# A change to a kernel

A Trainium2 kernel in raw Bass. Each change is traced through the code before it is run; then its result is given, and at the end why.

## The inputs

From the reference program:

~~~python
D_MODEL = 1024
BATCH = 1
SEQ = 512
DEPTH = 1
CHUNK = 64
Q_BLOCK = 128
SB_HEADS = 8
SB_HEAD_DIM = 64
SB_WIDTH = SB_HEADS * SB_HEAD_DIM
RET_HEADS = 4
RET_KEY_DIM = 128
RET_VALUE_DIM = 128
RET_QK_WIDTH = RET_HEADS * RET_KEY_DIM
RET_V_WIDTH = RET_HEADS * RET_VALUE_DIM
D_FF = 4 * D_MODEL
RMS_EPS = 1e-6
GN_EPS = 1e-5
ROPE_BASE = 10000.0
SPLIT_SIZES = (SB_WIDTH, SB_WIDTH, SB_WIDTH,
               RET_QK_WIDTH, RET_QK_WIDTH, RET_V_WIDTH, RET_V_WIDTH,
               D_MODEL, D_MODEL)
SPLIT_POINTS = tuple(int(p) for p in np.cumsum(SPLIT_SIZES)[:-1])
W_IN_COLS = int(sum(SPLIT_SIZES))
kernel_name = "sandwich_macaron_stickbreak_retention_hybrid"
_drawn_inputs = setup_inputs
def setup_inputs(seed: int = 0) -> dict:
    key = jax.random.key(seed)
    ks = jax.random.split(key, 20)
    def dense(k, fan_in, fan_out):
        return jax.random.normal(k, (DEPTH, fan_in, fan_out), jnp.float32) * fan_in ** -0.5
    def gain(k):
        return 1.0 + 0.02 * jax.random.normal(k, (DEPTH, D_MODEL), jnp.float32)
    return {
        "x": jax.random.normal(ks[0], (BATCH, SEQ, D_MODEL), jnp.float32),
        "g_ffn1_pre": gain(ks[1]),
        "g_ffn1_post": gain(ks[2]),
        "w_ffn1_gate": dense(ks[3], D_MODEL, D_FF),
        "w_ffn1_up": dense(ks[4], D_MODEL, D_FF),
        "w_ffn1_down": dense(ks[5], D_FF, D_MODEL),
        "g_mix_pre": gain(ks[6]),
        "w_in": dense(ks[7], D_MODEL, W_IN_COLS),
        "w_proj_sb": dense(ks[8], SB_WIDTH, D_MODEL),
        "w_proj_ret": dense(ks[9], RET_V_WIDTH, D_MODEL),
        "w_out": dense(ks[10], D_MODEL, D_MODEL),
        "g_mix_post": gain(ks[11]),
        "g_ffn2_pre": gain(ks[12]),
        "g_ffn2_post": gain(ks[13]),
        "w_ffn2_gate": dense(ks[14], D_MODEL, D_FF),
        "w_ffn2_up": dense(ks[15], D_MODEL, D_FF),
        "w_ffn2_down": dense(ks[16], D_FF, D_MODEL),
    }
def setup_inputs(seed=0):
    import zlib
    import numpy as np
    out = dict(_drawn_inputs(seed))
    spreads = {}
    factors = {'g_ffn1_pre': 2.904,
     'g_ffn1_post': 4.391,
     'g_mix_post': 11.022,
     'g_ffn2_pre': 19.849,
     'g_ffn2_post': 33.831}
    for name, (base, spread) in spreads.items():
        noise = np.random.default_rng([zlib.crc32(name.encode()), seed]).standard_normal(out[name].shape)
        drawn = base * np.exp(spread * noise) if base else spread * noise
        out[name] = __import__('jax').numpy.asarray(drawn.astype(out[name].dtype))
    for name, factor in factors.items():
        out[name] = (out[name] * factor).astype(out[name].dtype)
    return out
~~~

## The kernel

This version passes the check below. Parts that the changes do not touch are left out, as marked.

~~~python
from contextlib import ExitStack
import numpy as np
import concourse.bass as bass
from concourse import mybir
ALU = mybir.AluOpType
ACT = mybir.ActivationFunctionType
F32 = mybir.dt.float32
F32R = mybir.dt.float32r
P = 128
T = 512
D = 1024
KD = D // P
TT = T // P
FF = 4096
NF = FF // P
SBH, SBD = 8, 64
RH, RD = 4, 128
PAIRS = SBH * SBD // P
RMS_EPS, GN_EPS = 1e-6, 1e-5
ARENA = 212832
UNIT = KD * P
SLOTS = 4
AHEAD = 2
HALF = T // 2
KH = KD // 2
PRODUCTS = 7
NG = NF // 2
PE_ORDER = (1, 2, 6, 7, 5, 4, 3)
# ... lines 29 to 32 left out
LEFT = 3
PLACE = {7: 0, 5: 1, 4: 2, 3: 3, 1: 4, 2: 5, 6: 6}
RAW11, RAW21, RAW12, RAW22 = range(4)
FIRST_SPLITS = ((RAW11, 0, UNIT), (RAW21, 0, UNIT // 2), (RAW21, UNIT // 2, UNIT // 2), (RAW12, 0, UNIT // 2),
# ... lines 37 to 83 left out
def schedule_heads():
# ... lines 85 to 115 left out
    lead, last = 2 * KD + 4, per_pair * PAIRS - 6
    need = (len(FILLS) - 1) * KD
    events, at = fill[:lead], lead
# ... lines 119 to 123 left out
        at = upto
    return events
def build(nc, x, gains, w_gate1, w_up1, w_down1, w_in, w_proj_sb, w_proj_ret, w_out,
          w_gate2, w_up2, w_down2, const, decay_t, rope_t, x_mid, out):
    with ExitStack() as ctx:
# ... lines 129 to 131 left out
        def place(name, shape, dt=F32, at=None):
            size = -(-int(np.prod(shape[1:])) * 4 // 32) * 32
            off = top[0] if at is None else at
            if at is None:
                top[0] += size
            assert off + size <= ARENA, (name, off + size)
            return nc.alloc_sbuf_tensor_at(name, shape, dt, offset=base + off), off + size
# ... lines 139 to 145 left out
        x_tok, _ = place("x_tok", [P, TT, D])
        h_at = top[0]
        h_hi, _ = place("h_hi", [P, KD, T], F32R)
        h_lo, _ = place("h_lo", [P, KD, T], F32R)
        w_raw, _ = place("w_raw", [P, SLOTS, UNIT])
        w_hi, w_lo, w_sum = [], [], []
        for i in range(PRODUCTS):
            if i == SLOTS:
                mix_at = top[0]
            w_hi.append(place(f"w_hi{i}", [P, UNIT], F32R)[0])
            w_sum.append(place(f"w_sum{i}", [P, UNIT], at=top[0])[0])
            w_lo.append(place(f"w_lo{i}", [P, UNIT], F32R)[0])
# ... lines 158 to 171 stand in the diff
        s2_hi, e = place("s2_hi", [P, KH, HALF], F32R, at=e)
        s2, _ = place("s2", [P, KH, HALF], at=e)
        s2_lo, e = place("s2_lo", [P, KH, HALF], F32R, at=e)
        s3_hi, e = place("s3_hi", [P, KH, HALF], F32R, at=ea)
# ... lines 176 to 182 stand in the diff
        d_sum, e = place("d_sum", [P, DOWN_UNITS, UNIT], at=h_at)
        d_m1_raw = [place(f"d_m1_raw{i}", [P, UNIT], at=at)[0] for i, at in
                    enumerate((ea + 3 * UNIT * 4, ea, ea + UNIT * 4, 0))]
        d_t1, e = place("d_t1", [P, DOWN_UNITS // 2, UNIT], at=0)
        assert e <= h_at
        l_hi, l_lo, e = [], [], mix_at
        for i in range(LEFT):
            l_hi.append(place(f"l_hi{i}", [P, CHUNKS, HALF], F32R, at=e)[0])
            l_lo.append(place(f"l_lo{i}", [P, CHUNKS, HALF], F32R, at=e + UNIT * 4)[0])
# ... lines 192 to 198 left out
        g_m, e = place("g_m", [P, 2, D], at=act_at + 2 * NG * HALF * 4)
        junk_m, e = place("junk_m", [P, D], at=e)
        quarter = NG * HALF * 4
        g_f, e = place("g_f", [P, 2, D], at=act_at + 4096)
        b22_hi, e = place("b22_hi", [P, UNIT], F32R, at=e)
        a21_hi, e = place("a21_hi", [P, KH, HALF], F32R, at=act_at + quarter + 4096)
# ... lines 205 to 219 left out
        sp, e3 = place("sp", [P, 2, T], at=region)
        wt, e3 = place("wt", [P, 4, T], at=e3)
        gn_t, e3 = place("gn_t", [P, T], at=e3)
        cum_lo, e3 = place("cum_lo", [P, 2, 2, T - P], F32R, at=e3)
        cum, e3 = place("cum", [P, 2, T - P], at=e3)
        assert e3 <= en
        v_sb, e3 = place("v_sb", [P, TT, T], at=en)
        v_r, e3 = place("v_r", [P, TT, T], at=e3)
        qk_hi, e3 = place("qk_hi", [P, 2, 2, T], F32R, at=e3)
        qk_lo, e3 = place("qk_lo", [P, 2, 2, T], F32R, at=e3)
        qk_r, e3 = place("qk_r", [P, 2, T], at=e3)
        g_r, e3 = place("g_r", [P, T], at=e3)
        proj_t, e3 = place("proj_t", [P, T], at=e3)
# ... lines 233 to 244 left out
        ps = ctx.enter_context(nc.psum_tensor("ps", [P, 8, T], F32))
# ... lines 246 to 248 left out
        w_hi_done, w_lo_done, unit_done = sem("w_hi_done"), sem("w_lo_done"), sem("unit_done")
# ... lines 250 to 257 left out
        silu_done, a_done = sem("silu_done"), sem("a_done")
# ... lines 259 to 266 left out
        a1_kept, comb_done, s_hi_done, s_lo_done = sem("a1_kept"), sem("comb_done"), sem("s_hi_done"), sem("s_lo_done")
        t_done, copied, summed = sem("t_done"), sem("copied"), sem("summed")
# ... lines 269 to 292 left out
        def c(col, n=P):
            return cst[:, col:col + n]
# ... lines 295 to 300 left out
        assert o_tiles == score_tiles and s_tiles == sb_tiles
        O_SB, O_RET, FILL = 4, 5, 6
        GATE_BANK = (6, 7)
# ... lines 304 to 310 stand in the diff
            return ((6, 7, 0, 1), (2, 3, 4, 5))[par][j]
        def v_slot(j):
            return j + 1 if j in (4, 5) else j % SLOTS
# ... lines 314 to 319 left out
        def tok(t):
            return slice(t * P, (t + 1) * P)
        def block_of(t, dh):
# ... lines 323 to 328 stand in the diff
            j, half = {1: (0, 1), 7: (0, 0), 6: (0, 0), 4: (1, 0), 5: (0, 1), 2: (1, 1), 3: (0, 0)}[m]
            return act[:, j, half, c * CHUNKS:(c + 1) * CHUNKS, :]
        def t1_at(q):
            return d_t1[:, q, :] if q < DOWN_UNITS // 2 else d_sum[:, q - DOWN_UNITS // 2, :]
        def down_banks(m):
            return {1: (4, 6), 2: (4, 6), 6: (5, 7), 5: (5, 7), 3: (5, 7), 7: (0, 2), 4: (0, 2)}[m]
        def bank_two(first):
# ... lines 336 to 342 stand in the diff
        @block.sync
        def _(sp_eng):
            def load(u, slot, src, cols=UNIT):
# ... lines 346 to 354 left out
            def ffn_loads(fi, u0, wg, wu, wd, x_src):
                ud = u0 + PRODUCTS * NG
                def block(slot, p):
                    w = wg if slot in (RAW11, RAW21) else wu
                    d0 = 0 if slot in (RAW11, RAW12) else KH
                    return w.rearrange("(k p) c -> p k c", p=P)[:, d0:d0 + KH, bass.ts(p, 2 * P)]
                def fetch(slot, src, used=None):
                    if used is not None:
# ... lines 363 to 393 left out
                sp_eng.wait_ge(comb_done, 8 * fi + 8)
                m1_load(0)
                sp_eng.wait_ge(unit_done, ud - PRODUCTS + PE_ORDER.index(2) + 1)
# ... lines 397 to 400 left out
                sp_eng.wait_ge(unit_done, ud - PRODUCTS + PE_ORDER.index(7) + 1)
                m1_load(1)
                m1_load(2)
                sp_eng.wait_ge(unit_done, ud - PRODUCTS + PE_ORDER.index(5) + 1)
# ... lines 405 to 476 left out
        def _(pe):
            def evacuated(f):
                kind, p = FILLS[f]
                if kind in ("q", "k"):
                    pe.wait_ge(q_lo_done, 2 * p + "qk".index(kind) + 1)
                elif kind in ("qr", "kr"):
                    pe.wait_ge(rope_mul, 3 * (2 * p + ("qr", "kr").index(kind)) + 3)
                else:
                    pe.wait_ge(g_copied, p + 1)
            def bank_read(i):
                tile = score_tiles[i]
                if tile[1] < 2:
                    pe.wait_ge(w_raw_done, sb_tiles.index(tile) + 1)
                else:
                    pe.wait_ge(w_ret, ret_tiles.index(tile) + 1)
            def product(bank, w_at, src_hi, src_lo, first, last, out_cols=slice(0, T)):
                (slot, col) = w_at
                wh, wl = w_hi[slot][:, col:col + P], w_lo[slot][:, col:col + P]
# ... lines 495 to 497 left out
            def row_product(bank, s_hi, s_lo, slot, col, first, last):
                wh, wl = w_hi[slot][:, col:col + T], w_lo[slot][:, col:col + T]
                pe.matmul(ps[:, bank, :], s_hi, wh, start=first, stop=False)
                pe.matmul(ps[:, bank, :], s_hi, wl, start=False, stop=False)
                return pe.matmul(ps[:, bank, :], s_lo, wh, start=False, stop=last)
            def unit(u, slot, bank, hi, lo, nk=KD):
                pe.wait_ge(w_lo_done, u + 1)
                for k in range(nk):
                    last = product(bank, (slot, k * P), hi[:, k, :], lo[:, k, :], k == 0, k == nk - 1)
                last.then_inc(unit_done, 1)
            def transposed(n, t):
                pe.wait_ge(xn_done, TT * n + t + 1)
                for k in range(KD):
                    mm = pe.transpose(ps[:, 2 * t + k // 4, tok(k % 4)], XN[n][:, t % 2, k * P:(k + 1) * P],
                                      c(IDENT))
                mm.then_inc(xt_done, 1)
            def blocks(bank, weights, hi, lo, first, last):
                for f in range(2):
                    o = ps[:, bank, f * HALF:(f + 1) * HALF]
                    for k in range(KH):
                        col = (2 * k + f) * P
                        wh, wl = weights[0][:, col:col + P], weights[1][:, col:col + P]
                        pe.matmul(o, wh, hi[:, k, :], start=first and f == 0 and k == 0, stop=False,
                                  skip_group_check=True)
                        pe.matmul(o, wh, lo[:, k, :], start=False, stop=False, skip_group_check=True)
                        mm = pe.matmul(o, wl, hi[:, k, :], start=False, stop=last and k == KH - 1,
                                       skip_group_check=True)
# ... lines 525 to 535 stand in the diff
                    if d == 0:
                        pe.wait_ge(h_lo_done, 2 * TT * fi + 2)
                        pe.wait_ge(a1_kept, 2 * fi + 1)
                elif d == 0:
                    pe.wait_ge(h_lo_done, 2 * TT * fi + TT)
                mm = blocks(B_GATE[half], FIRST_AT[(RAW11, RAW21)[d]], *((A11, A12), (A21, A22))[half][d], d == 0, d == 1)
                if half == 0 or d == 1:
                    mm.then_inc(unit_done, 1)
            def first_up(fi, u0, half, d):
                if half == 0:
                    pe.wait_ge(w_lo_done, u0 + (5, 7)[d])
                    if d == 0:
                        pe.wait_ge(a1_kept, 2 * fi + 2)
# ... lines 549 to 555 stand in the diff
                    pe.wait_ge(silu_done, 2 * NG * fi + 2)
                else:
                    pe.wait_ge(a_done, p * 2 + (b0 - 2))
# ... lines 559 to 570 stand in the diff
                if second:
# ... lines 572 to 589 stand in the diff
            def up_rest(fi, u0):
                for d in range(2):
                    first_gate(fi, u0, 1, d)
# ... lines 593 to 595 left out
                with pe.Fori(1, NG // 2) as turn:
# ... lines 597 to 599 left out
            def down_unit(fi, ud, u, tiles=(0, 1), last=False):
                ph, q = divmod(u, DOWN_UNITS)
                m, n = DOWN_ORDER[ph], u // 2
                wh, wl, lh, ll = w_hi[u % SLOTS], w_lo[u % SLOTS], l_hi[n % LEFT], l_lo[n % LEFT]
                first = m in (1, 7, 6) and q == 0
                for g in range(2):
                    cols = slice(g * T, (g + 1) * T)
                    for tile in tiles:
                        o, at = ps[:, down_banks(m)[tile], :], slice(tile * P, (tile + 1) * P)
                        sh, sl = lh[:, 2 * (q % 2) + g, at], ll[:, 2 * (q % 2) + g, at]
                        pe.matmul(o, sh, wh[:, cols], start=first and g == 0, stop=False, skip_group_check=True)
                        pe.matmul(o, sh, wl[:, cols], start=False, stop=False, skip_group_check=True)
                        mm = pe.matmul(o, sl, wh[:, cols], start=False, stop=last and g == 1, skip_group_check=True)
                return mm
            def down(fi, u0, between):
                ud = u0 + PRODUCTS * NG
# ... lines 616 to 622 stand in the diff
                            pe.wait_ge(d_copied, 2 * fi + 2)
                        elif m == 5:
                            pe.wait_ge(d_summed, 4 * fi + 2)
                        elif m == 2:
                            pe.wait_ge(d_copied, 2 * fi + 1)
                        elif m == 3:
                            pe.wait_ge(d_summed, 4 * fi + 4)
                    pe.wait_ge(l_lo_done, PRODUCTS * CHUNKS * fi + n + 1)
                    if n < PRODUCTS * CHUNKS - 1:
                        for u in (2 * n, 2 * n + 1):
                            pe.wait_ge(w_lo_done, ud + u + 1)
                            down_unit(fi, ud, u, last=m in (3, 4) and u % DOWN_UNITS == DOWN_UNITS - 1
                                      ).then_inc(unit_done, 1)
                    else:
                        for tile in range(2):
                            for u in (2 * n, 2 * n + 1):
                                if tile == 0:
                                    pe.wait_ge(w_lo_done, ud + u + 1)
                                mm = down_unit(fi, ud, u, (tile,), u == 2 * n + 1)
                                if tile == 1:
                                    mm.then_inc(unit_done, 1)
                            if tile == 0:
                                mm.then_inc(y_half, 1)
# ... lines 646 to 660 left out
            def values_sb(t):
                pe.wait_ge(h_lo_done, TT + t + 1)
                for j in range(4):
# ... lines 664 to 666 left out
                    for kk in range(2):
                        k = 2 * j + kk
                        mm = row_product(2 * t, h_hi[:, k, tok(t)], h_lo[:, k, tok(t)], u % SLOTS, kk * T,
                                         k == 0, k == KD - 1)
                    if t == TT - 1:
                        mm.then_inc(unit_done, 1)
                if t < TT - 1:
                    mm.then_inc(v_ready, 1)
            def values_r(j, tiles, last):
                u = U_V + 4 + j
                pe.wait_ge(w_lo_done, u + 1)
                for kk in range(2):
                    k = 2 * j + kk
                    for t in tiles:
                        mm = row_product(2 * t + 1, h_hi[:, k, tok(t)], h_lo[:, k, tok(t)], v_slot(4 + j), kk * T,
# ... lines 682 to 701 left out
            for ev in events:
                if ev[0] == "mm":
# ... lines 704 to 713 left out
                    mm = product(FILL + f % 2, (u % SLOTS, k * P), h_hi[:, k, :], h_lo[:, k, :],
# ... lines 715 to 717 left out
                elif ev[0] == "z":
                    p, hh, b = ev[1]
                    W = T - b * P
# ... lines 721 to 725 left out
                    if hh == 0:
# ... lines 727 to 729 left out
                        for k_part, q_part, turn in ((qk_hi, qk_hi, 0), (qk_hi, qk_lo, 1), (qk_lo, qk_hi, 2)):
                            for h2 in range(2):
                                r = slice(h2 * SBD, (h2 + 1) * SBD)
                                mm = pe.matmul(ps[:, (nz + h2) % 4, 0:W], k_part[r, p % 2, 1, keys],
# ... lines 734 to 742 left out
                elif ev[0] == "s":
                    p, hh, b = ev[1]
                    W = T - b * P
                    zi = score_tiles.index(ev[1])
                    pe.wait_ge(sp_hi_done, ns + 1)
                    pe.matmul(ps[:, zi % 4, 0:W], tri[:, 0:P], sp_hi[:, hh, 0:W], start=False, stop=True,
                              skip_group_check=True)
                    pe.wait_ge(sp_lo_done, ns + 1)
                    mm = pe.matmul(ps[:, zi % 4, 0:W], tri[:, 0:P], sp_lo[:, hh, 0:W], start=False, stop=True,
                                   skip_group_check=True)
# ... lines 753 to 761 left out
                elif ev[0] == "o":
                    p, hh, b = ev[1]
                    W = T - b * P
# ... lines 765 to 813 left out
            for k in range(KD - LAST):
                pe.wait_ge(w_lo_done, U_OUT + k + 1)
                pe.wait_ge(m_lo_done, k + 1)
                for t in (3, 0, 1, 2):
# ... lines 818 to 822 left out
                    for dh in range(2):
                        mm = out_part(k, t, dh)
                mm.then_inc(unit_done, 1)
            def last_out(t, halves=(0, 1)):
                if halves == (0, 1):
                    for k in range(KD - LAST, KD):
# ... lines 829 to 831 left out
                        for dh in halves:
                            mm = out_part(k, t, dh)
                    mm.then_inc(y_ready, 1)
                    return
                for k in range(KD - LAST, KD):
                    mm = out_part(k, t, halves[0])
# ... lines 838 to 855 left out
        def _(act_eng):
# ... lines 857 to 868 left out
            def y_spread(n, t, last_unit=None):
# ... lines 870 to 878 left out
                first = n != 1 and t >= 2
# ... lines 880 to 901 left out
            def stream_hi(n, t):
# ... lines 903 to 907 left out
                else:
# ... lines 909 to 912 left out
                    act_eng.activation(a22_hi[:, :, tok(t - 2)], block_of(t, 1), ACT.Copy).then_inc(h_hi_done, 1)
# ... lines 914 to 917 left out
            def comb_hi(fi, m):
                hi, whole = {6: (s2_hi, s2), 7: (s3_hi, s3), 5: (s1_hi, s1), 3: (s4_hi, s4)}[m]
                act_eng.wait_ge(comb_done, 8 * fi + {7: 5, 6: 6, 3: 7, 5: 8}[m])
                act_eng.activation(hi[:, :, :], whole[:, :, :], ACT.Copy).then_inc(s_hi_done, 1)
            def weights_hi(fi, u0, p, m):
                slot = PLACE[m]
                if m in (1, 2, 3):
# ... lines 925 to 927 left out
                    act_eng.activation(w_hi[slot][:, :], w_raw[:, raw, :], ACT.Copy).then_inc(w_hi_done, 1)
                else:
                    sum_made(fi, p, m)
                    act_eng.activation(w_hi[slot][:, :], w_sum[slot][:, :], ACT.Copy).then_inc(w_hi_done, 1)
            def return_wait(u0, p, m):
                if isinstance(p, int) and p == 1:
                    wait(act_eng, unit_done, u0 + FIRST_FREE.get(m, PLACE[m] + 1 - SLOTS))
                else:
                    act_eng.wait_ge(unit_done, p * PRODUCTS + (u0 + PE_ORDER.index(m) + 1 - PRODUCTS))
            def sum_made(fi, p, m):
                act_eng.wait_ge(t_done, p * 4 + (fi * N_T + T_ORDER.index(m) - 3))
            def first_hi(fi, u0, i):
                raw, c0, cols = FIRST_SPLITS[i]
# ... lines 941 to 945 left out
                act_eng.activation(FIRST_AT[raw][0][:, c0:c0 + cols], w_raw[:, raw, c0:c0 + cols], ACT.Copy
                                   ).then_inc(w_hi_done, 1)
            def first_silu(fi, u0, half):
                act_eng.wait_ge(unit_done, u0 + (2, 5)[half])
                act_eng.activation(act[:, :, half, 0, :], bank_cols(B_GATE[half]), ACT.Silu
                                   ).then_inc(silu_done, 1)
# ... lines 952 to 982 stand in the diff
                    if last:
                        chunk_hi(fi, ud, 0)
                    else:
                        weights_hi(fi, u0, p + 1, 2)
                    keep_m7(fi, u0, p)
                    if last:
                        unit_hi(fi, ud, 0)
                        chunk_hi(fi, ud, 1)
                        unit_hi(fi, ud, 1)
# ... lines 992 to 998 stand in the diff
                comb_hi(fi, 5)
                comb_hi(fi, 3)
                first_silu(fi, u0, 1)
# ... lines 1002 to 1006 left out
                with act_eng.Fori(1, NG // 2 - 1) as turn:
# ... lines 1008 to 1010 left out
                turn_of(NG - 2, 0)
                turn_of(NG - 1, 1, True)
                for n in range(1, PRODUCTS * CHUNKS):
# ... lines 1014 to 1025 left out
                    if n == 5:
                        act_eng.wait_ge(unit_done, ud + DOWN_UNITS)
                        act_eng.activation(d_m1[:, :, :], bank_two(4), ACT.Copy).then_inc(d_copied, 1)
                    if n == 9:
                        act_eng.wait_ge(unit_done, ud + 2 * DOWN_UNITS)
                        act_eng.activation(d_m7[:, :, :], bank_two(0), ACT.Copy).then_inc(d_copied, 1)
                    between(n)
            def chunk_hi(fi, ud, n):
# ... lines 1034 to 1036 left out
                if m == 1:
                    act_eng.wait_ge(a_done, NF * fi + 2 * CHUNKS * (c + 1))
                elif m in (7, 6, 5, 3):
                    act_eng.wait_ge(f_sum, 16 * fi + CHUNKS * (7, 6, 5, 3).index(m) + c + 1)
                act_eng.activation(l_hi[n % LEFT][:, :, :], left_of(m, c), ACT.Copy).then_inc(l_hi_done, 1)
# ... lines 1042 to 1137 left out
            for ev in events:
# ... lines 1139 to 1152 left out
                elif ev[0] == "z":
                    p, hh, b = ev[1]
                    W = T - b * P
# ... lines 1156 to 1172 left out
                elif ev[0] == "split" and ev[1][1] == 0:
                    b = ev[1][2]
                    W = T - b * P
# ... lines 1176 to 1188 left out
                elif ev[0] == "s":
                    p, hh, b = ev[1]
                    W = T - b * P
# ... lines 1192 to 1261 left out
        def _(dve):
# ... lines 1263 to 1299 left out
            def stream_lo(n, t):
                dve.wait_ge(h_hi_done, TT * n + t + 1)
                if n == 1 or t < 2:
                    hi, lo = (h_hi, h_lo) if n == 1 else (a1_hi, a1_lo)
# ... lines 1304 to 1312 left out
            def stream_sums(n, t):
                made_before = 4 * n + 4 * (t - 2)
                dve.wait_ge(a1_kept, n + t - 1)
                dve.tensor_tensor(half(s3, t), a1[:, 0:KH, tok(t - 2)], block_of(t, 0), ALU.subtract).then_inc(comb_done, 1)
                dve.wait_ge(comb_done, made_before + 1)
                dve.tensor_tensor(half(s2, t), block_of(t, 1), half(s3, t), ALU.subtract).then_inc(comb_done, 1)
                if n:
                    dve.wait_ge(x_left[1], 32)
                dve.wait_ge(comb_done, made_before + 2)
                dve.tensor_tensor(half(s4, t), a1[:, KH:KD, tok(t - 2)], half(s2, t), ALU.subtract).then_inc(comb_done, 1)
                dve.tensor_tensor(half(s1, t), half(s2, t), a1[:, 0:KH, tok(t - 2)], ALU.add).then_inc(comb_done, 1)
            def comb_lo(fi, m):
                dve.wait_ge(s_hi_done, 4 * fi + (6, 7, 5, 3).index(m) + 1)
                hi, lo, whole = {6: (s2_hi, s2_lo, s2), 7: (s3_hi, s3_lo, s3), 5: (s1_hi, s1_lo, s1),
                                 3: (s4_hi, s4_lo, s4)}[m]
                if m in (6, 7):
                    dve.wait_ge(comb_done, 8 * fi + 8)
                dve.tensor_tensor(lo[:, :, :], whole[:, :, :], hi[:, :, :].bitcast(F32), ALU.subtract
                                  ).then_inc(s_lo_done, 1)
            def weights_lo(fi, u0, p, m):
                slot = PLACE[m]
                dve.wait_ge(w_hi_done, p * PRODUCTS + (u0 + SPLIT_ORDER.index(m) + 1))
                if m in (1, 2, 3):
                    whole_w = w_raw[:, {1: RAW11, 2: RAW21, 3: RAW22}[m], :]
                else:
                    if m in (6, 7):
                        dve.wait_ge(t_done, p * 4 + (fi * N_T - {6: 1, 7: 2}[m]))
                    whole_w = w_sum[slot][:, :]
                dve.tensor_tensor(w_lo[slot][:, :], whole_w, w_hi[slot][:, :].bitcast(F32), ALU.subtract
                                  ).then_inc(w_lo_done, 1)
            def first_lo(u0, i):
                raw, c0, cols = FIRST_SPLITS[i]
                hi, lo = FIRST_AT[raw]
# ... lines 1346 to 1348 left out
            def free(u0, p, m):
                if isinstance(p, int) and p == 1:
                    wait(dve, unit_done, u0 + FIRST_FREE.get(m, PLACE[m] + 1 - SLOTS))
                else:
                    dve.wait_ge(unit_done, p * PRODUCTS + (u0 + PE_ORDER.index(m) + 1 - PRODUCTS))
            def sum_t3(fi, u0, p):
# ... lines 1355 to 1357 left out
                dve.tensor_tensor(w_sum[PLACE[7]][:, :], w_raw[:, RAW22, :], w_raw[:, RAW12, :], ALU.subtract
                                  ).then_inc(t_done, 1)
            def sum_t1(fi, u0, p):
                free(u0, p, 5)
                dve.tensor_tensor(w_sum[PLACE[5]][:, :], w_raw[:, RAW12, :], w_raw[:, RAW11, :], ALU.subtract
                                  ).then_inc(t_done, 1)
            def sum_t2(fi, u0, p):
# ... lines 1365 to 1367 left out
                dve.tensor_tensor(w_sum[PLACE[6]][:, :], w_sum[PLACE[7]][:, :],
                                  w_raw[:, RAW11, :], ALU.add).then_inc(t_done, 1)
            def sum_t4(fi, u0, p):
                dve.wait_ge(t_done, p * 4 + (fi * N_T - 2))
                free(u0, p, 4)
# ... lines 1373 to 1399 stand in the diff
                dve.wait_ge(unit_done, u0 + (4, 7)[half])
# ... lines 1401 to 1412 stand in the diff
                        weights_lo(fi, u0, p + 1, 2)
                        sum_t3(fi, u0, p + 1)
                    if last:
                        chunk_lo(fi, 0)
# ... lines 1417 to 1438 stand in the diff
                comb_lo(fi, 5)
                comb_lo(fi, 3)
                weights_lo(fi, u0, 1, 1)
                weights_lo(fi, u0, 1, 2)
                sum_t3(fi, u0, 1)
# ... lines 1444 to 1449 stand in the diff
                with dve.Fori(1, NG // 2 - 1) as turn:
                    i = turn * 2
                    for j in range(2):
                        turn_of(i + j, j)
                turn_of(NG - 2, 0)
                turn_of(NG - 1, 1, True)
                for n in range(PRODUCTS * CHUNKS):
# ... lines 1457 to 1463 left out
                    elif 18 <= n < 18 + CHUNKS:
# ... lines 1465 to 1467 left out
                    if n == 9:
                        dve.wait_ge(d_copied, 2 * fi + 2)
                        dve.tensor_tensor(d_m7[:, :, :], d_m7[:, :, :], d_m1[:, :, :], ALU.add).then_inc(d_summed, 1)
                    if n == 13:
                        dve.wait_ge(unit_done, ud + 3 * DOWN_UNITS)
                        dve.tensor_tensor(d_u2[:, :, :], d_m1[:, :, :], bank_two(5), ALU.add).then_inc(d_summed, 1)
                    if n == 17:
                        dve.wait_ge(unit_done, ud + 4 * DOWN_UNITS)
                        dve.wait_ge(d_summed, 4 * fi + 2)
                        dve.tensor_tensor(bank_two(0), d_u2[:, :, :], bank_two(0), ALU.add).then_inc(d_summed, 1)
                    if n == 21:
# ... lines 1479 to 1481 left out
                        dve.tensor_tensor(ps[:, 3, :], d_m7[:, 1, :], ps[:, 7, :], ALU.add).then_inc(d_summed, 1)
                    between(n)
            def negative(fi, q):
                dve.wait_ge(r_load[q], 16 * fi + 16)
                dve.tensor_scalar(d_sum[:, q, :], d_sum[:, q, :], -1.0, None, op0=ALU.mult).then_inc(b_neg, 1)
# ... lines 1487 to 1623 left out
            for ev in events:
# ... lines 1625 to 1654 left out
                elif ev[0] == "z":
                    p, hh, b = ev[1]
                    W = T - b * P
# ... lines 1658 to 1670 left out
                elif ev[0] == "split" and ev[1][1] == 0:
                    b = ev[1][2]
                    W = T - b * P
# ... lines 1674 to 1823 left out
~~~

## The check

Each version is built for the chip and then run in the instruction-level simulator with its race detector on. The run must end, and the outputs must be finite and agree with the reference within bounds. A version can fail by a data race, a semaphore race, a deadlock, NaN or inf, wrong values, a read of memory that it has not written, or a refusal by the build. The simulator fills memory that was never written with NaN and refuses most reads of bytes that still belong to an earlier tile. The race detector takes semaphore waits and drains, with what follows from them, as order. Queue order serves between TensorE's matmuls and transposes, except in the row-tile case below; on another engine it does not order a compute instruction's write after an earlier compute instruction's read, whatever the distance. It also counts as data races, when nothing orders them, two engines on one PSUM bank and 32-partition quadrant, reads included; two matmuls from different row tiles of one tiling mode into one bank and quadrant; and two Pool instructions in which different Q7 cores both read or both write the same 16 partitions, the cores being counted from each operand's start partition. A wait on an engine's compute instruction covers its earlier compute instructions. Most reads of SBUF or PSUM bytes last written under another tensor's name are refused, padding included.

## Change 1, to the kernel above

~~~diff
--- before.py
+++ after.py
@@ -158,14 +158,14 @@
         act_at = top[0]
         assert act_at % LINE == 0
         act, ea = place("act", [P, 2, 2, NG, HALF], at=act_at)
-        a22_hi, e = place("a22_hi", [P, KH, HALF], F32R, at=0)
-        a22_lo, e = place("a22_lo", [P, KH, HALF], F32R, at=e)
-        s4_hi, e = place("s4_hi", [P, KH, HALF], F32R, at=e)
-        s4, _ = place("s4", [P, KH, HALF], at=e)
-        s4_lo, e = place("s4_lo", [P, KH, HALF], F32R, at=e)
+        a22_both, e = place("a22_both", [P, 2, KH, HALF], F32R, at=0)
+        a22_hi, a22_lo = a22_both[:, 0, :, :], a22_both[:, 1, :, :]
+        s4, _ = place("s4", [P, KH, HALF], at=e + KH * HALF * 4)
+        s4_both, e = place("s4_both", [P, 2, KH, HALF], F32R, at=e)
+        s4_hi, s4_lo = s4_both[:, 0, :, :], s4_both[:, 1, :, :]
         assert e == h_at
-        a1_hi, e = place("a1_hi", [P, KD, HALF], F32R, at=h_at)
-        a1_lo, e = place("a1_lo", [P, KD, HALF], F32R, at=e)
+        a1_both, e = place("a1_both", [P, 2, KD, HALF], F32R, at=h_at)
+        a1_hi, a1_lo = a1_both[:, 0, :, :], a1_both[:, 1, :, :]
         s1_hi, e = place("s1_hi", [P, KH, HALF], F32R, at=e)
         s1, _ = place("s1", [P, KH, HALF], at=e)
         s1_lo, e = place("s1_lo", [P, KH, HALF], F32R, at=e)
@@ -176,7 +176,8 @@
         s3, _ = place("s3", [P, KH, HALF], at=e)
         s3_lo, e = place("s3_lo", [P, KH, HALF], F32R, at=e)
         a1, e1 = place("a1", [P, KD, HALF], at=e)
-        m7_c, _ = place("m7_c", [P, T], at=e)
+        m7_c, e3 = place("m7_c", [P, T], at=e)
+        m3_c, _ = place("m3_c", [P, T], at=e3)
         m1_c, e = place("m1_c", [P, T], at=e1)
         u2_c, e = place("u2_c", [P, T], at=e)
         assert e <= small_at
@@ -304,7 +305,7 @@
         G_PRE1, G_POST1, G_PRE_MIX, G_POST_MIX, G_PRE2, G_POST2 = range(6)
         G_TILE = (g_f[:, 0, :], g_m[:, 0, :], g_m[:, 1, :], g_f[:, 0, :], g_f[:, 1, :], g_m[:, 0, :])
         XN, JUNK = (xn_f, xn_m, xn_f), (junk_f, junk_m, junk_f)
-        B_UP, B_M2, B_DOWN = (0, 1), 2, 3
+        B_UP, B_M2, B_DOWN = ((6, 7), (0, 1)), (4, 5), (2, 3)
         B_GATE, B_FIRST_UP = (0, 1), (2, 3)
         LAST = SLOTS
         def merge_bank(par, j):
@@ -323,6 +324,10 @@
             return ps[:, 2 * t + dh, :].rearrange("p (k c) -> p k c", c=P)
         def pair_cols(tile):
             return tile[:, :].rearrange("p (f t) -> p f t", f=2)
+        def sums_of(banks):
+            return ps[:, banks[0]:banks[1] + 1, 0:HALF]
+        def low_of(banks):
+            return ps[:, banks[0]:banks[1] + 1, HALF:T]
         def bank_cols(bank):
             return ps[:, bank, :].rearrange("p (f t) -> p f t", f=2)
         def left_of(m, c):
@@ -336,7 +341,8 @@
             return ps[:, first:first + 3:2, :]
         N_T = 4 * (NG - 1)
         T_ORDER = (7, 6, 4, 5)
-        N_SUMS = 3 * (NG - 1)
+        SUMS, COPIES = 6, 4
+        N_SUMS, N_COPIES = SUMS * (NG - 1), COPIES * (NG - 1)
         FIRST_AT = {RAW11: (w_hi[PLACE[1]], w_lo[PLACE[1]]), RAW21: (w_hi[PLACE[2]], w_lo[PLACE[2]]),
                     RAW12: (w_hi[PLACE[6]], w_lo[PLACE[6]]), RAW22: (b22_hi, b22_lo)}
         block = ctx.enter_context(nc.Block())
@@ -525,11 +531,24 @@
                 return mm
             A11, A12 = (a1_hi[:, 0:KH], a1_lo[:, 0:KH]), (a1_hi[:, KH:KD], a1_lo[:, KH:KD])
             A21, A22 = (a21_hi, a21_lo), (a22_hi, a22_lo)
-            def product_of(m, bank):
-                stream = {1: A11, 2: A12, 3: (s4_hi, s4_lo), 4: A22, 5: (s1_hi, s1_lo), 6: (s2_hi, s2_lo),
+            def product_of(m, banks):
+                hi, lo = {1: A11, 2: A12, 3: (s4_hi, s4_lo), 4: A22, 5: (s1_hi, s1_lo), 6: (s2_hi, s2_lo),
                           7: (s3_hi, s3_lo)}[m]
-                blocks(bank, (w_hi[PLACE[m]], w_lo[PLACE[m]]), *stream, m in (1, 2, 7), m in (2, 3, 4)
-                       ).then_inc(unit_done, 1)
+                both = {2: a1_both[:, :, KH:KD, :], 3: s4_both, 4: a22_both}.get(m)
+                for f in range(2):
+                    o = ps[:, banks[f], 0:HALF]
+                    for k in range(KH):
+                        col = (2 * k + f) * P
+                        wh, wl = w_hi[PLACE[m]][:, col:col + P], w_lo[PLACE[m]][:, col:col + P]
+                        first, last = m in (1, 2, 7) and k == 0, m in (2, 3, 4) and k == KH - 1
+                        if both is None:
+                            pe.matmul(o, wh, hi[:, k, :], start=first, stop=False, skip_group_check=True)
+                            pe.matmul(o, wh, lo[:, k, :], start=False, stop=False, skip_group_check=True)
+                        else:
+                            pe.matmul(ps[:, banks[f], :].rearrange("p (s t) -> p s t", s=2), wh, both[:, :, k, :],
+                                      start=first, stop=False, skip_group_check=True)
+                        mm = pe.matmul(o, wl, hi[:, k, :], start=False, stop=last, skip_group_check=True)
+                mm.then_inc(unit_done, 1)
             def first_gate(fi, u0, half, d):
                 if half == 0:
                     pe.wait_ge(w_lo_done, u0 + (1, 3)[d])
@@ -549,7 +568,7 @@
                 blocks(B_FIRST_UP[half], FIRST_AT[(RAW12, RAW22)[d]], *((A11, A12), (A21, A22))[half][d], d == 0, d == 1
                        ).then_inc(unit_done, 1)
             def pair(fi, u0, p, par, second=False):
-                b0, c0, n0 = fi * NF, fi * N_SUMS - 3, u0
+                b0, c0, k0, n0 = fi * NF, fi * N_SUMS - SUMS, fi * N_COPIES - COPIES, u0
                 bank = B_UP[par]
                 pe.wait_ge(w_lo_done, p * PRODUCTS + (n0 + 1))
                 if second:
@@ -559,12 +578,12 @@
                 product_of(1, bank)
                 pe.wait_ge(w_lo_done, p * PRODUCTS + (n0 + 2))
                 if second:
-                    pe.wait_ge(a_done, b0 + 1)
-                else:
-                    pe.wait_ge(summed, p * 3 + (c0 - 2))
+                    pe.wait_ge(comb_done, 8 * fi + 8)
+                else:
+                    pe.wait_ge(summed, p * SUMS + (c0 - 4))
                 product_of(2, B_M2)
                 pe.wait_ge(w_lo_done, p * PRODUCTS + (n0 + 4))
-                pe.wait_ge(copied, p * 3 + (c0 + 1))
+                pe.wait_ge(copied, p * COPIES + (k0 + 1))
                 if second:
                     pe.wait_ge(s_lo_done, 4 * fi + 1)
                 product_of(6, bank)
@@ -572,18 +591,18 @@
                     pe.wait_ge(s_lo_done, 4 * fi + 2)
                     pe.wait_ge(a_done, b0 + 2)
                 else:
-                    pe.wait_ge(summed, p * 3 + c0)
+                    pe.wait_ge(summed, p * SUMS + (c0 - 1))
                 product_of(7, B_DOWN)
                 pe.wait_ge(w_lo_done, p * PRODUCTS + (n0 + 5))
-                pe.wait_ge(copied, p * 3 + (c0 + 2))
+                pe.wait_ge(copied, p * COPIES + (k0 + 2))
                 if second:
                     pe.wait_ge(s_lo_done, 4 * fi + 3)
                 product_of(5, bank)
                 pe.wait_ge(w_lo_done, p * PRODUCTS + (n0 + 6))
-                pe.wait_ge(copied, p * 3 + (c0 + 3))
+                pe.wait_ge(copied, p * COPIES + (k0 + 3))
                 product_of(4, B_DOWN)
                 pe.wait_ge(w_lo_done, p * PRODUCTS + (n0 + 7))
-                pe.wait_ge(summed, p * 3 + (c0 + 2))
+                pe.wait_ge(summed, p * SUMS + (c0 + 3))
                 if second:
                     pe.wait_ge(s_lo_done, 4 * fi + 4)
                 product_of(3, bank)
@@ -616,7 +635,10 @@
                 for n in range(PRODUCTS * CHUNKS):
                     m = DOWN_ORDER[n // CHUNKS]
                     if n % CHUNKS == 0:
-                        if m == 7:
+                        if m == 1:
+                            pe.wait_ge(summed, N_SUMS * (fi + 1) - 4)
+                            pe.wait_ge(a_done, NF * (fi + 1) - 2)
+                        elif m == 7:
                             pe.wait_ge(summed, N_SUMS * (fi + 1))
                             pe.wait_ge(a_done, NF * (fi + 1))
                         elif m == 4:
@@ -952,31 +974,35 @@
             def keep_m1(fi, u0, p, par):
                 act_eng.wait_ge(unit_done, p * PRODUCTS + (u0 + 1))
                 act_eng.wait_ge(silu_done, p * 2 + (2 * NG * fi - 1))
-                act_eng.activation(m1_c[:, :], ps[:, B_UP[par], :], ACT.Copy).then_inc(copied, 1)
+                act_eng.activation(pair_cols(m1_c), sums_of(B_UP[par]), ACT.Copy).then_inc(copied, 1)
             def keep_u2(fi, u0, p, par):
                 act_eng.wait_ge(unit_done, p * PRODUCTS + (u0 + 3))
                 act_eng.wait_ge(silu_done, p * 2 + 2 * NG * fi)
-                act_eng.activation(u2_c[:, :], ps[:, B_UP[par], :], ACT.Copy).then_inc(copied, 1)
+                act_eng.activation(pair_cols(u2_c), sums_of(B_UP[par]), ACT.Copy).then_inc(copied, 1)
             def keep_m7(fi, u0, p):
                 act_eng.wait_ge(unit_done, p * PRODUCTS + (u0 + 4))
                 if isinstance(p, int) and p == 1:
                     act_eng.wait_ge(comb_done, 8 * fi + 8)
                 else:
                     act_eng.wait_ge(a_done, p * 2 + (NF * fi - 1))
-                act_eng.activation(m7_c[:, :], ps[:, B_DOWN, :], ACT.Copy).then_inc(copied, 1)
+                act_eng.activation(pair_cols(m7_c), sums_of(B_DOWN), ACT.Copy).then_inc(copied, 1)
+            def keep_low(fi, u0, p, par):
+                act_eng.wait_ge(unit_done, p * PRODUCTS + (u0 + PRODUCTS))
+                act_eng.wait_ge(a_done, p * 2 + NF * fi)
+                act_eng.activation(pair_cols(m3_c), low_of(B_UP[par]), ACT.Copy).then_inc(copied, 1)
             def silu(p, sums, second):
                 act_eng.wait_ge(summed, sums)
                 act_eng.activation(act[:, :, 1 if second else 0, p, :], pair_cols(u2_c if second else m1_c),
                                    ACT.Silu).then_inc(silu_done, 1)
             def ffn(fi, u0, between):
                 ud = u0 + PRODUCTS * NG
-                c0 = N_SUMS * fi - 3
+                c0 = N_SUMS * fi - SUMS
                 def turn_of(p, par, last=False):
                     weights_hi(fi, u0, p, 5)
                     weights_hi(fi, u0, p, 4)
                     keep_m1(fi, u0, p, par)
                     weights_hi(fi, u0, p, 3)
-                    silu(p, p * 3 + (c0 + 1), False)
+                    silu(p, p * SUMS + (c0 + 2), False)
                     if not last:
                         weights_hi(fi, u0, p + 1, 1)
                     keep_u2(fi, u0, p, par)
@@ -992,7 +1018,8 @@
                     else:
                         weights_hi(fi, u0, p + 1, 7)
                         weights_hi(fi, u0, p + 1, 6)
-                    silu(p, p * 3 + (c0 + 3), True)
+                    silu(p, p * SUMS + (c0 + 5), True)
+                    keep_low(fi, u0, p, par)
                 first_silu(fi, u0, 0)
                 comb_hi(fi, 6)
                 comb_hi(fi, 7)
@@ -1373,27 +1400,34 @@
                 dve.wait_ge(raw_full[RAW21], p * 16 + (raw_turn(u0) * 16 + 16))
                 dve.tensor_tensor(w_sum[PLACE[4]][:, :], w_raw[:, RAW21, :],
                                   w_sum[PLACE[6]][:, :], ALU.subtract).then_inc(t_done, 1)
-            def gate_first(u0, p, copies):
+            def add_parts(tile, banks, sums):
+                dve.tensor_tensor(pair_cols(tile), pair_cols(tile), sums_of(banks), ALU.add).then_inc(summed, 1)
+                dve.wait_ge(summed, sums + 1)
+                dve.tensor_tensor(pair_cols(tile), pair_cols(tile), low_of(banks), ALU.add).then_inc(summed, 1)
+            def gate_first(u0, p, copies, sums):
                 dve.wait_ge(copied, copies)
                 dve.wait_ge(unit_done, p * PRODUCTS + (u0 + PE_ORDER.index(2) + 1))
-                dve.tensor_tensor(m1_c[:, :], m1_c[:, :], ps[:, B_M2, :], ALU.add).then_inc(summed, 1)
+                add_parts(m1_c, B_M2, sums)
             def up_second(u0, p, par, copies):
                 dve.wait_ge(copied, copies)
                 dve.wait_ge(unit_done, p * PRODUCTS + (u0 + PE_ORDER.index(5) + 1))
-                dve.tensor_tensor(m7_c[:, :], m7_c[:, :], ps[:, B_UP[par], :], ALU.add).then_inc(summed, 1)
-            def gate_second(u0, p):
+                dve.tensor_tensor(pair_cols(m7_c), pair_cols(m7_c), sums_of(B_UP[par]), ALU.add).then_inc(summed, 1)
+            def gate_second(u0, p, sums):
                 dve.wait_ge(unit_done, p * PRODUCTS + (u0 + PE_ORDER.index(4) + 1))
-                dve.tensor_tensor(u2_c[:, :], u2_c[:, :], ps[:, B_DOWN, :], ALU.add).then_inc(summed, 1)
+                add_parts(u2_c, B_DOWN, sums)
             def gated_second(p, silus, sums):
                 a = act[:, :, 1, p, :]
                 dve.wait_ge(silu_done, silus)
                 dve.wait_ge(summed, sums)
                 dve.tensor_tensor(a, a, pair_cols(m7_c), ALU.mult).then_inc(a_done, 1)
-            def gated_first(u0, p, par, silus):
+            def up_first(p, par, copies):
+                dve.wait_ge(copied, copies)
+                dve.tensor_tensor(pair_cols(m3_c), pair_cols(m3_c), sums_of(B_UP[par]), ALU.add).then_inc(summed, 1)
+            def gated_first(p, silus, sums):
                 a = act[:, :, 0, p, :]
                 dve.wait_ge(silu_done, silus)
-                dve.wait_ge(unit_done, p * PRODUCTS + (u0 + PE_ORDER.index(3) + 1))
-                dve.tensor_tensor(a, a, bank_cols(B_UP[par]), ALU.mult).then_inc(a_done, 1)
+                dve.wait_ge(summed, sums)
+                dve.tensor_tensor(a, a, pair_cols(m3_c), ALU.mult).then_inc(a_done, 1)
             def first_gated(fi, u0, half):
                 a = act[:, :, half, 0, :]
                 dve.wait_ge(silu_done, 2 * NG * fi + half + 1)
@@ -1401,12 +1435,11 @@
                 dve.tensor_tensor(a, a, bank_cols(B_FIRST_UP[half]), ALU.mult).then_inc(a_done, 1)
             def ffn(fi, u0, between):
                 ud = u0 + PRODUCTS * NG
-                c0, s0 = N_SUMS * fi - 3, 2 * NG * fi
+                c0, k0, s0 = N_SUMS * fi - SUMS, N_COPIES * fi - COPIES, 2 * NG * fi
                 def turn_of(p, par, last=False):
-                    weights_lo(fi, u0, p, 6)
                     weights_lo(fi, u0, p, 5)
                     weights_lo(fi, u0, p, 4)
-                    gate_first(u0, p, p * 3 + (c0 + 1))
+                    gate_first(u0, p, p * COPIES + (k0 + 1), p * SUMS + c0)
                     weights_lo(fi, u0, p, 3)
                     if not last:
                         weights_lo(fi, u0, p + 1, 1)
@@ -1417,22 +1450,24 @@
                         negative(fi, 0)
                         negative(fi, 1)
                         unit_lo(ud, 0)
-                    up_second(u0, p, par, p * 3 + (c0 + 3))
+                    up_second(u0, p, par, p * COPIES + (k0 + 3))
                     if last:
                         negative(fi, 2)
                         negative(fi, 3)
                         unit_lo(ud, 1)
                     else:
                         sum_t2(fi, u0, p + 1)
-                    gate_second(u0, p)
+                    gate_second(u0, p, p * SUMS + (c0 + 3))
                     if last:
                         chunk_lo(fi, 1)
                     else:
                         weights_lo(fi, u0, p + 1, 7)
                         sum_t4(fi, u0, p + 1)
+                        weights_lo(fi, u0, p + 1, 6)
                         sum_t1(fi, u0, p + 1)
-                    gated_second(p, p * 2 + (s0 + 2), p * 3 + (c0 + 2))
-                    gated_first(u0, p, par, p * 2 + (s0 + 1))
+                    up_first(p, par, p * COPIES + (k0 + 4))
+                    gated_second(p, p * 2 + (s0 + 2), p * SUMS + (c0 + 3))
+                    gated_first(p, p * 2 + (s0 + 1), p * SUMS + (c0 + 6))
                 comb_lo(fi, 6)
                 first_gated(fi, u0, 0)
                 comb_lo(fi, 7)
@@ -1444,6 +1479,7 @@
                 sum_t2(fi, u0, 1)
                 weights_lo(fi, u0, 1, 7)
                 sum_t4(fi, u0, 1)
+                weights_lo(fi, u0, 1, 6)
                 sum_t1(fi, u0, 1)
                 first_gated(fi, u0, 1)
                 turn_of(1, 1)
~~~

### Trace

1. Hunks in order.
- Placement: `a22_both` [P,2,4,256] at 0, `s4_both` after it, `s4` over its lo half, `a1_both` at `h_at`; hi and lo become views.
- `m3_c` [P,512] is placed after `m7_c`, inside `a1`.
- Banks: `B_UP` ((6,7),(0,1)), `B_M2` (4,5), `B_DOWN` (2,3).
- Helpers `sums_of` (columns 0:256 of two banks) and `low_of` (256:512).
- `SUMS` 6, `COPIES` 4, so `N_SUMS` = 90 and `N_COPIES` = 60.
- `product_of` uses one bank per f; m = 2, 3, 4 use a 512-column matmul on `both`.
- `pair`: new counts; the `second` wait before product 2 becomes `comb_done`.
- `down`: new waits for m = 1.
- ACT: copies through `sums_of`, new `keep_low`, new silu counts.
- DVE: `add_parts`, `up_first`, `gated_first` on `m3_c`; `weights_lo(6)` moves one turn earlier.

2. Placement. `a22_both` takes 8192 bytes and `s4_both` takes 8192 to 16384 = `h_at`. `s4` at 12288 covers the lo half as before. `a1` is 8192 bytes; `m7_c` and `m3_c` take 2048 each, so nothing grows. `comb_lo` writes the lo half under `s4_both` before the wait `s_lo_done >= 4*fi+4` that precedes product 3.

3. Written-bits. The Trainium skill, "PSUM — Partial Sum Buffer", states that a starting matmul clears the bits of the whole bank on the 32-partition quadrants that it writes, and that a later one overwrites where the bit is clear. Product 1 starts on 0:256 of each up bank; products 6 and 5 add there. In product 3, k = 0 adds on 0:256 and overwrites 256:512, and later k add on both. Products 7 and 4 behave the same way in banks 2, 3. Product 2 starts with all 512 columns. Each output is 512 fp32, one bank. The low halves are always written by the PE before `low_of` reads them.

4. Counts, fi = 0, c0 = -6, k0 = -4. In turn p, with base 6(p-1): `gate_first` gives +1, +2, `up_second` +3, `gate_second` +4, +5, `up_first` +6. Silu waits +2 and +5, which match. Copies in ACT order are m1, u2, m7, low = 4(p-1)+1 to +4, matching the PE and DVE waits. For p = 15 `summed` ends at 90 = `N_SUMS`.

5. PE waits in a middle turn, p = 5. Product 2 waits `summed >= 30-10 = 20`; turn 4 has base 18, and 20 is the second read of banks 4, 5. Product 7 waits `summed >= 23`, the second read of banks 2, 3 in turn 4. Product 3 waits 27, `up_second` of turn 5. Product 1 waits `a_done >= 2p-2 = 8`; turn q gives 2q+1 and 2q+2, so 8 is `gated_first` of turn 3, which follows `up_first` on the DVE and, through `copied`, `keep_low` of turn 3. Banks 0, 1 are then free.

6. Do two engines meet on the up banks at the end of a turn? `keep_low` (ACT) waits for product 3; `up_first` (DVE) waits `copied` +4; these are ordered. `keep_u2` precedes `keep_m7`, whose copy `up_second` waits for. `gate_first` waits for the copy of `m1_c` and reads banks 4, 5 only. No pair overlaps.

7. `m3_c`. `keep_low` of turn p waits `a_done >= 2p`, which is `gated_first` of turn p-1, the last reader. For p = 1 the bytes still hold `a1`; `keep_m7` earlier waited `comb_done >= 8`, and that wait holds back the later ACT instructions. `gated_first` waits +6, after `up_first`. Closed by those three lines.

8. Deadlock? `gated_second` now sits behind `up_first`, which needs `keep_low`, product 3, `summed` +3 and `w_lo_done` for m = 3; the last two come earlier in the DVE turn. `weights_lo(p+1, 6)` needs `weights_hi(p+1, 6)`, which needs `sum_t2`, issued earlier, and stands before silu and `keep_low` on ACT. Its wait `t_done >= 4p'-1` is `sum_t4`, third in `T_ORDER`, just before it. The order of `w_lo_done` increments stays 1, 2, 7, 6, 5, 4, 3, since only `sum_t1`, `first_gated` and the gated ops changed sides. `sum_t1(p+1)` needs product 5 of turn p, which is reachable. No cycle shows.

9. First turn, p = 1, par = 1: up banks 0, 1, the banks of `B_GATE`. Product 1 waits `silu_done >= 2`, both first silus. Product 7 on banks 2, 3 waits `a_done >= 2`, both `first_gated` reads. Product 2 writes banks 4, 5 after `comb_done >= 8`. The earlier readers, at `block_of(2, dh)`, include `stream_sums` (DVE, covered by `comb_done`) and `stream_hi` (ACT, `a22_hi` from bank 5). `first_gate` half 1 waits `h_lo_done >= TT`, and `stream_lo` waits `h_hi_done`, so this read is covered. The `a21_hi` copy lines are left out.

10. Second turn, p = 2: banks 6, 7 are first used, after `a_done >= 2`. `block_of(3, ·)` readers are covered as in step 9, since the PE has already passed both waits. In the ACT loop lines left out, parity must match the DVE's `turn_of(i + j, j)`; the diff leaves them alone.

11. Entry to `down`. m = 1 writes banks 4 and 6. `summed >= 86` is base 84 + 2, the last read of bank 4 in turn 15. `a_done >= 30` is `gated_first` of turn 14, whose par 0 used banks 6, 7. The next user of banks 5, 7 is later on the PE and has the same cover. m = 7 writes banks 0, 2 after `summed >= 90` and `a_done >= 32`. No deadlock arises: these DVE steps do not need a down unit.

12. Same-engine neighbours on DVE. In `add_parts` the second add waits `summed >= sums+1`. With `sums` = base, the first add gives base+1; with base+3, it gives base+4, since `up_second` precedes it. Is `u2_c` copied before `gate_second`? `up_second` waited copies +3, which includes +2. Each add has one PSUM input. `keep_m1` rewriting `m1_c` waits `silu_done >= 2p-1`, after both adds. `keep_m7` waits `a_done >= 2p-1`, still `gated_second` of turn p-1, as the increment order is kept.

13. `d_m1_raw` at `ea` and at 0, and `d_t1`: their writes wait on `unit_done`, unchanged in count. Reads of `a22_both` and `s4_both` end with the PE products. The second FFN reaches `a22_both` bytes under that name through `stream_hi` and `stream_lo`. Lines 1304 to 1312 are left out; their indexing now applies to views rather than tensors, as does `first_lo`-style `.bitcast`, which the printed lines already apply to slices.

14. Values. The low half of the up bank holds only product 3's hi-times-lo term, and `up_first` adds it to sums of 1, 6, 5, 3. `up_second` reads columns 0:256 before product 3, as needed. The gate sums add both parts.

15. Weighing. No printed line leaves an access unordered. The riskiest new access is the ACT read and write in `keep_low`, closed by `unit_done >= 7p+u0+7`, `a_done >= 2p+NF*fi` and the DVE's `copied` +4 wait. The remaining doubt is the float32r matmul with a two-level moving operand, on which the Trainium skill does not say more than the 512-column limit. The version should pass.

Verdict before the run: it passes the check (chance of passing: 77 in 100).

### Result

The version passed the check. It also gave the right result on a Trainium2 chip.

## Why change 1 passed

A near version read memory that it had not written, or went out of bounds:

~~~text
RuntimeError: Attempt to read data for sbuf tensor a1_both_94 (id: 52) accessed memory that's potentially conflicting with
  - a1_hi_86 (line 138, 
~~~

From that version to this one (the hunks that bear on the fault; 3 others are left out):

~~~diff
--- before.py
+++ after.py
@@ -159,12 +159,12 @@
         assert act_at % LINE == 0
         act, ea = place("act", [P, 2, 2, NG, HALF], at=act_at)
-        a22_hi, e = place("a22_hi", [P, KH, HALF], F32R, at=0)
-        a22_lo, e = place("a22_lo", [P, KH, HALF], F32R, at=e)
-        s4_hi, e = place("s4_hi", [P, KH, HALF], F32R, at=e)
-        s4, _ = place("s4", [P, KH, HALF], at=e)
-        s4_lo, e = place("s4_lo", [P, KH, HALF], F32R, at=e)
+        a22_both, e = place("a22_both", [P, 2, KH, HALF], F32R, at=0)
+        a22_hi, a22_lo = a22_both[:, 0, :, :], a22_both[:, 1, :, :]
+        s4, _ = place("s4", [P, KH, HALF], at=e + KH * HALF * 4)
+        s4_both, e = place("s4_both", [P, 2, KH, HALF], F32R, at=e)
+        s4_hi, s4_lo = s4_both[:, 0, :, :], s4_both[:, 1, :, :]
         assert e == h_at
-        a1_hi, e = place("a1_hi", [P, KD, HALF], F32R, at=h_at)
-        a1_lo, e = place("a1_lo", [P, KD, HALF], F32R, at=e)
+        a1_both, e = place("a1_both", [P, 2, KD, HALF], F32R, at=h_at)
+        a1_hi, a1_lo = a1_both[:, 0, :, :], a1_both[:, 1, :, :]
         s1_hi, e = place("s1_hi", [P, KH, HALF], F32R, at=e)
         s1, _ = place("s1", [P, KH, HALF], at=e)
@@ -173,7 +173,4 @@
         s2, _ = place("s2", [P, KH, HALF], at=e)
         s2_lo, e = place("s2_lo", [P, KH, HALF], F32R, at=e)
-        a1_both, _ = place("a1_both", [P, 2, KD, HALF], F32R, at=h_at)
-        a22_both, e22 = place("a22_both", [P, 2, KH, HALF], F32R, at=0)
-        s4_both, _ = place("s4_both", [P, 2, KH, HALF], F32R, at=e22)
         s3_hi, e = place("s3_hi", [P, KH, HALF], F32R, at=ea)
         s3, _ = place("s3", [P, KH, HALF], at=e)
~~~

The easiest break lay in the new moving operands of `product_of`, such as `a1_both[:, :, KH:KD, :]`, which read hi and lo in one matmul. The check refuses most reads of bytes last written under another tensor's name. That rule comes from the check and the message.

The line that keeps it right is `a1_hi, a1_lo = a1_both[:, 0, :, :], a1_both[:, 1, :, :]`, with its twins for `a22_both` and `s4_both`. Every write to `a1_hi` or `a1_lo` is then a write to `a1_both`.

The near version kept `place("a1_hi", ...)` and `place("a1_lo", ...)`, 8192 bytes each, and laid a separate 16384-byte `a1_both` over them at `h_at`. The writes went under the old names, so the read of `a1_both_94` conflicted with `a1_hi_86`. The message does not name the reader; it is likely product 2, which comes before 4 and 3 in `PE_ORDER`. The addresses are the same in both versions, so that overlay likely does no harm on a chip (not run).

Other overlays remain; one is `s4` on the lo half of `s4_both`. `comb_lo` rewrites those bytes as `s4_lo`, and product 3 first waits `s_lo_done >= 4 * fi + 4`.

The trace in hindsight. The forecast was right. Steps 1 and 2 decided it: hi and lo are views, and `comb_lo` rewrites the lo half of `s4_both`. The trace did not name the writers of `a1_both` and ranked `keep_low` riskiest.

Step 3 is false in "Each output is 512 fp32": only the matmuls on `both` write 512 columns; those into `o` write 256. The counts of steps 4, 5, 7, 8, 11 and 12 recompute.

Steps 9, 10, 11 and 13 rested on left-out lines: the `a21_hi` copy, the ACT loop parity, `unit_lo` and `chunk_lo`, and `stream_lo`. The pass settles these for the checker; the chip run settles the float32r matmul with a two-level moving operand.

To carry over. When a change reads two adjacent buffers through one wider tensor, check that their writers write under that tensor's name, for example by making the old names views of it, as here: the check refuses most reads of bytes last written under the name of a separate tensor placed on the same bytes.
